# Mixer projections regrouped into uniform 512-column segments, with explicit per-group step plans for scores, turns and values

A Trainium2 kernel in Tile, reviewed for correctness before it was run.

## The reference

~~~python
import jax, jax.numpy as jnp
from jax import lax
import numpy as np
D_MODEL = 1024
BATCH = 1
SEQ = 256
DEPTH = 2
N_HEADS = 16
HEAD_DIM = 64
ATTN_DIM = N_HEADS * HEAD_DIM
ROT_DIM = HEAD_DIM // 4
ROPE_THETA = 500000.0
D_FF = 2816
FFN_RESIDUAL_WEIGHT = 0.5
N_A_LAYERS = DEPTH // 2
N_B_LAYERS = DEPTH - N_A_LAYERS
DILATION_PAIRS = ((128, 1), (512, 4), (2048, 16))
MOBA_BLOCK = 256
MOBA_TOPK = 3
MOBA_Q_CHUNK = 32
RMS_EPS = 1e-6
kernel_name = 'hybrid_dilated_moba_yoco'
def rmsnorm(x, g):
    xf = x.astype(jnp.float32)
    y = xf * lax.rsqrt(jnp.mean(xf * xf, axis=-1, keepdims=True) + RMS_EPS)
    return (y * g.astype(jnp.float32)).astype(x.dtype)
def swiglu(h, w_gate, w_up, w_down):
    return (jax.nn.silu(h @ w_gate) * (h @ w_up)) @ w_down
def partial_rotary(t, pos):
    half = ROT_DIM // 2
    inv_freq = ROPE_THETA ** (-jnp.arange(half, dtype=jnp.float32) / half)
    ang = pos.astype(jnp.float32)[:, None] * inv_freq[None, :]
    cos, sin = jnp.cos(ang), jnp.sin(ang)
    tf = t.astype(jnp.float32)
    x1, x2 = tf[..., :half], tf[..., half:ROT_DIM]
    out = jnp.concatenate([x1 * cos - x2 * sin, x1 * sin + x2 * cos, tf[..., ROT_DIM:]], axis=-1)
    return out.astype(t.dtype)
def dilated_branch(q, k, v, window, dil):
    B, H, S, Dh = q.shape
    blk = window // dil
    span = blk * dil
    s_pad = -(-S // span) * span
    L = s_pad // dil
    nb = L // blk
    def to_sub(t):
        t = jnp.pad(t, ((0, 0), (0, 0), (0, s_pad - S), (0, 0)))
        t = t.reshape(B, H, L, dil, Dh).transpose(0, 1, 3, 2, 4)
        return t.reshape(B, H, dil, nb, blk, Dh)
    qs, ks, vs = to_sub(q), to_sub(k), to_sub(v)
    def with_prev(t):
        prev = jnp.pad(t, ((0, 0), (0, 0), (0, 0), (1, 0), (0, 0), (0, 0)))[:, :, :, :-1]
        return jnp.concatenate([prev, t], axis=4)
    kk, vv = with_prev(ks), with_prev(vs)
    s = jnp.einsum('bhrnqd,bhrnkd->bhrnqk', qs, kk).astype(jnp.float32) * (HEAD_DIM ** -0.5)
    qi = jnp.arange(blk)[:, None]
    kj = jnp.arange(2 * blk)[None, :]
    diff = blk + qi - kj
    band = (diff >= 0) & (diff <= blk)
    has_prev = (jnp.arange(nb)[:, None, None] > 0) | (kj[None] >= blk)
    mask = band[None] & has_prev
    s = jnp.where(mask, s, -jnp.inf)
    m = jnp.max(s, axis=-1, keepdims=True)
    p = jnp.exp(s - m)
    l = jnp.sum(p, axis=-1, keepdims=True)
    o = jnp.einsum('bhrnqk,bhrnkd->bhrnqd', (p / l).astype(v.dtype), vv)
    lse = m + jnp.log(l)
    def from_sub(t):
        X = t.shape[-1]
        t = t.reshape(B, H, dil, L, X).transpose(0, 1, 3, 2, 4).reshape(B, H, s_pad, X)
        return t[:, :, :S]
    return from_sub(o), from_sub(lse)[..., 0]
def mixer_a(h, w_qkv, w_o, pos):
    B, S, _ = h.shape
    qkv = (h @ w_qkv).reshape(B, S, 3, N_HEADS, HEAD_DIM).transpose(2, 0, 3, 1, 4)
    q, k, v = partial_rotary(qkv[0], pos), partial_rotary(qkv[1], pos), qkv[2]
    outs, lses = [], []
    for window, dil in DILATION_PAIRS:
        o_i, lse_i = dilated_branch(q, k, v, window, dil)
        outs.append(o_i)
        lses.append(lse_i)
    wts = jax.nn.softmax(jnp.stack(lses, axis=0), axis=0)
    o = jnp.sum(wts[..., None] * jnp.stack(outs, axis=0).astype(jnp.float32), axis=0).astype(h.dtype)
    return o.transpose(0, 2, 1, 3).reshape(B, S, ATTN_DIM) @ w_o
def shared_kv(h_stream, kv_norm, kv_w, pos):
    B, S, _ = h_stream.shape
    hn = rmsnorm(h_stream, kv_norm)
    kv = (hn @ kv_w).reshape(B, S, 2, N_HEADS, HEAD_DIM).transpose(2, 0, 3, 1, 4)
    k, v = partial_rotary(kv[0], pos), kv[1]
    s_pad = -(-S // MOBA_BLOCK) * MOBA_BLOCK
    pad = ((0, 0), (0, 0), (0, s_pad - S), (0, 0))
    k_pad, v_pad = jnp.pad(k, pad), jnp.pad(v, pad)
    nb = s_pad // MOBA_BLOCK
    k_mean = jnp.mean(k_pad.reshape(B, N_HEADS, nb, MOBA_BLOCK, HEAD_DIM).astype(jnp.float32), axis=3)
    return k_pad, v_pad, k_mean.astype(k.dtype)
def mixer_b(h, w_q, w_o, k_pad, v_pad, k_mean, pos):
    B, S, _ = h.shape
    q = (h @ w_q).reshape(B, S, N_HEADS, HEAD_DIM).transpose(0, 2, 1, 3)
    q = partial_rotary(q, pos)
    nb = k_mean.shape[2]
    ksel = min(MOBA_TOPK, nb)
    k_blocks = k_pad.reshape(B, N_HEADS, nb, MOBA_BLOCK, HEAD_DIM)
    v_blocks = v_pad.reshape(B, N_HEADS, nb, MOBA_BLOCK, HEAD_DIM)
    n_chunks = S // MOBA_Q_CHUNK
    q_chunks = q.reshape(B, N_HEADS, n_chunks, MOBA_Q_CHUNK, HEAD_DIM).transpose(2, 0, 1, 3, 4)
    gather = jax.vmap(jax.vmap(lambda blocks, idx: blocks[idx]))
    scale = HEAD_DIM ** -0.5
    def chunk_attend(args):
        c, qc = args
        t = c * MOBA_Q_CHUNK + jnp.arange(MOBA_Q_CHUNK)
        own = (c * MOBA_Q_CHUNK) // MOBA_BLOCK
        gate = jnp.einsum('bhqd,bhnd->bhqn', qc, k_mean).astype(jnp.float32)
        gate = jnp.where(jnp.arange(nb) < own, gate, -jnp.inf)
        _, sel = lax.top_k(gate, ksel)
        valid = sel < own
        k_s = gather(k_blocks, sel)
        v_s = gather(v_blocks, sel)
        s_sel = jnp.einsum('bhqd,bhqnkd->bhqnk', qc, k_s).astype(jnp.float32) * scale
        s_sel = jnp.where(valid[..., None], s_sel, -jnp.inf).reshape(B, N_HEADS, MOBA_Q_CHUNK, ksel * MOBA_BLOCK)
        k_o = lax.dynamic_slice_in_dim(k_pad, own * MOBA_BLOCK, MOBA_BLOCK, axis=2)
        v_o = lax.dynamic_slice_in_dim(v_pad, own * MOBA_BLOCK, MOBA_BLOCK, axis=2)
        s_own = jnp.einsum('bhqd,bhkd->bhqk', qc, k_o).astype(jnp.float32) * scale
        causal = (own * MOBA_BLOCK + jnp.arange(MOBA_BLOCK))[None, :] <= t[:, None]
        s_own = jnp.where(causal, s_own, -jnp.inf)
        p = jax.nn.softmax(jnp.concatenate([s_sel, s_own], axis=-1), axis=-1).astype(qc.dtype)
        p_sel = p[..., :ksel * MOBA_BLOCK].reshape(B, N_HEADS, MOBA_Q_CHUNK, ksel, MOBA_BLOCK)
        p_own = p[..., ksel * MOBA_BLOCK:]
        return (jnp.einsum('bhqnk,bhqnkd->bhqd', p_sel, v_s)
                + jnp.einsum('bhqk,bhkd->bhqd', p_own, v_o))
    out = lax.map(chunk_attend, (jnp.arange(n_chunks), q_chunks))
    out = out.transpose(1, 0, 3, 2, 4).reshape(B, S, ATTN_DIM)
    return out @ w_o
def setup_inputs(seed: int = 0) -> dict:
    key = jax.random.key(seed)
    ks = jax.random.split(key, 18)
    f32 = jnp.float32
    def w(k, shape, fan_in):
        return jax.random.normal(k, shape, f32) * (fan_in ** -0.5)
    def gain(k, shape):
        return 1.0 + 0.02 * jax.random.normal(k, shape, f32)
    return {
        'x': jax.random.normal(ks[0], (BATCH, SEQ, D_MODEL), f32),
        'ffn1_norm': gain(ks[1], (DEPTH, D_MODEL)),
        'ffn1_w_gate': w(ks[2], (DEPTH, D_MODEL, D_FF), D_MODEL),
        'ffn1_w_up': w(ks[3], (DEPTH, D_MODEL, D_FF), D_MODEL),
        'ffn1_w_down': w(ks[4], (DEPTH, D_FF, D_MODEL), D_FF),
        'mix_norm': gain(ks[5], (DEPTH, D_MODEL)),
        'ffn2_norm': gain(ks[6], (DEPTH, D_MODEL)),
        'ffn2_w_gate': w(ks[7], (DEPTH, D_MODEL, D_FF), D_MODEL),
        'ffn2_w_up': w(ks[8], (DEPTH, D_MODEL, D_FF), D_MODEL),
        'ffn2_w_down': w(ks[9], (DEPTH, D_FF, D_MODEL), D_FF),
        'a_w_qkv': w(ks[10], (N_A_LAYERS, D_MODEL, 3 * ATTN_DIM), D_MODEL),
        'a_w_o': w(ks[11], (N_A_LAYERS, ATTN_DIM, D_MODEL), ATTN_DIM),
        'kv_norm': gain(ks[12], (D_MODEL,)),
        'kv_w': w(ks[13], (D_MODEL, 2 * ATTN_DIM), D_MODEL),
        'b_w_q': w(ks[14], (N_B_LAYERS, D_MODEL, ATTN_DIM), D_MODEL),
        'b_w_o': w(ks[15], (N_B_LAYERS, ATTN_DIM, D_MODEL), ATTN_DIM),
        'final_norm': gain(ks[16], (D_MODEL,)),
    }
def reference(x, ffn1_norm, ffn1_w_gate, ffn1_w_up, ffn1_w_down, mix_norm,
              ffn2_norm, ffn2_w_gate, ffn2_w_up, ffn2_w_down, a_w_qkv, a_w_o,
              kv_norm, kv_w, b_w_q, b_w_o, final_norm):
    pos = jnp.arange(x.shape[1], dtype=jnp.int32)
    h = x
    shared = None
    for layer in range(DEPTH):
        h = h + FFN_RESIDUAL_WEIGHT * swiglu(rmsnorm(h, ffn1_norm[layer]),
                                             ffn1_w_gate[layer], ffn1_w_up[layer], ffn1_w_down[layer])
        hn = rmsnorm(h, mix_norm[layer])
        if layer < N_A_LAYERS:
            h = h + mixer_a(hn, a_w_qkv[layer], a_w_o[layer], pos)
        else:
            j = layer - N_A_LAYERS
            h = h + mixer_b(hn, b_w_q[j], b_w_o[j], shared[0], shared[1], shared[2], pos)
        h = h + FFN_RESIDUAL_WEIGHT * swiglu(rmsnorm(h, ffn2_norm[layer]),
                                             ffn2_w_gate[layer], ffn2_w_up[layer], ffn2_w_down[layer])
        if layer == N_A_LAYERS - 1:
            shared = shared_kv(h, kv_norm, kv_w, pos)
    return rmsnorm(h, final_norm)
_drawn_inputs = setup_inputs
def setup_inputs(seed=0):
    import zlib
    import numpy as np
    out = dict(_drawn_inputs(seed))
    spreads = {}
    factors = {'ffn1_norm': 4.464,
     'mix_norm': 6.527,
     'ffn2_norm': 5.076,
     'kv_norm': 8.0,
     'final_norm': 2.859}
    for name, (base, spread) in spreads.items():
        noise = np.random.default_rng([zlib.crc32(name.encode()), seed]).standard_normal(out[name].shape)
        drawn = base * np.exp(spread * noise) if base else spread * noise
        out[name] = __import__('jax').numpy.asarray(drawn.astype(out[name].dtype))
    for name, factor in factors.items():
        out[name] = (out[name] * factor).astype(out[name].dtype)
    return out
~~~

## The kernel before

This version passed the check below.

~~~python
from contextlib import ExitStack
import numpy as np
import concourse.bass as bass
import concourse.tile as tile
from concourse import mybir
from concourse.masks import make_identity
from concourse._compat import with_exitstack
F32 = mybir.dt.float32
F32R = mybir.dt.float32r
AF = mybir.ActivationFunctionType
ALU = mybir.AluOpType
P = 128
S = 256
NT = S // P
D = 1024
KD = D // P
F = 2816
KF = F // P
H = 16
DH = 64
HG = 4
NG = H // HG
ROT = 16
HALF = ROT // 2
LEAD = 4
EPS = 1e-6
SCALE = DH ** -0.5
BIG = 1e30
GAINS = [("ffn1_norm", 0), ("mix_norm", 0), ("ffn2_norm", 0), ("kv_norm", None),
         ("ffn1_norm", 1), ("mix_norm", 1), ("ffn2_norm", 1)]
def shape_constants():
    inv = np.float32(500000.0) ** (-np.arange(HALF, dtype=np.float32) / np.float32(HALF))
    ang = np.arange(S, dtype=np.float32)[:, None] * inv.astype(np.float32)[None, :]
    cos, sin = np.cos(ang).astype(np.float32), np.sin(ang).astype(np.float32)
    rot = np.zeros((NT, P, 2, ROT), np.float32)
    for t in range(NT):
        c, s = cos[t * P:(t + 1) * P], sin[t * P:(t + 1) * P]
        rot[t, :, 0] = np.concatenate([c, c], axis=1)
        rot[t, :, 1] = np.concatenate([-s, s], axis=1)
    diff = np.arange(S)[:, None] - np.arange(S)[None, :]
    causal = diff >= 0
    count = np.zeros((S, S), np.float32)
    for window, dil in ((128, 1), (512, 4), (2048, 16)):
        count += causal & (diff <= window) & (diff % dil == 0)
    masks = np.zeros((2, P, 3 * P), np.float32)
    for i, c in enumerate((count, causal.astype(np.float32))):
        with np.errstate(divide="ignore"):
            m = np.where(c > 0, np.log(np.maximum(c, 1)) / SCALE, -BIG).astype(np.float32)
        masks[i, :, :P] = m[:P, :P]
        masks[i, :, P:] = m[P:]
    return rot, masks
@with_exitstack
def trunk(ctx: ExitStack, tc: tile.TileContext, a: dict, out: bass.AP):
    nc = tc.nc
    PS = bass.MemoryType.PSUM
    const = ctx.enter_context(tc.tile_pool(name="const", bufs=1))
    rawp = ctx.enter_context(tc.tile_pool(name="rawp", bufs=4))
    wp = ctx.enter_context(tc.tile_pool(name="wp", bufs=8))
    xp = ctx.enter_context(tc.tile_pool(name="xp", bufs=1))
    ap_ = ctx.enter_context(tc.tile_pool(name="ap", bufs=22))
    ep = ctx.enter_context(tc.tile_pool(name="ep", bufs=5))
    pp = ctx.enter_context(tc.tile_pool(name="pp", bufs=2))
    sp = ctx.enter_context(tc.tile_pool(name="sp", bufs=4))
    accp = ctx.enter_context(tc.tile_pool(name="accp", bufs=5, space=PS))
    trp = ctx.enter_context(tc.tile_pool(name="trp", bufs=3, space=PS))
    def atile(shape, dt=F32, name="a"):
        return ap_.tile(shape, dt, tag="a", name=name)
    def acc(name):
        return accp.tile([P, 512], F32, tag="acc", name=name)
    def flat(ap):
        return ap.rearrange("p c n -> p (c n)")
    def parts_of(hi, lo, src, scale=1.0, later=None):
        def rest():
            if isinstance(scale, float):
                nc.vector.tensor_sub(lo, src, hi.bitcast(F32))
            else:
                nc.vector.scalar_tensor_tensor(lo, src, scale, hi.bitcast(F32), op0=ALU.mult, op1=ALU.subtract)
        nc.scalar.activation(hi, src, AF.Copy, scale=scale)
        (later or (lambda call: call()))(rest)
    def etile(name, dt=F32):
        return ep.tile([P, S], dt, tag="e", name=name)
    def trt(name):
        return trp.tile([P, 512], F32, tag="tr", name=name)
    hT = const.tile([P, KD, S], F32, name="hT")
    gT = const.tile([P, len(GAINS) * KD], F32, name="gT")
    nc.scalar.dma_start(gT, a["gains"])
    early = [rawp.tile([P, 2, 1, S], F32, tag="raw", name=f"raw_0_{k}") for k in range(2)]
    for k, raw in enumerate(early):
        nc.scalar.dma_start(raw[:, 0, 0], a["ffn1_w_gate"][0][k * P:(k + 1) * P, :S])
    BF16 = mybir.dt.bfloat16
    fill = const.tile([P, 512], BF16, name="fill")
    nc.vector.memset(fill, 1.0)
    busy = trt("busy")
    for i in range(8):
        nc.tensor.matmul(busy, fill[:, :P], fill, start=True, stop=True)
    mean = const.tile([P, 1], F32, name="mean")
    nc.vector.memset(mean, 1.0 / D)
    ones = const.tile([P, P], F32, name="ones")
    nc.vector.memset(ones, 1.0)
    expo = const.tile([P, 1], F32, name="expo")
    nc.vector.memset(expo, -0.5)
    def table(func, after):
        scrap = sp.tile([P, 1], F32, tag="scrap", name="scrap")
        nc.scalar.activation(scrap, after, func, scale=0.0)
    table(AF.Silu, expo)
    ident = const.tile([P, P], F32, name="ident")
    make_identity(nc, ident)
    rot = const.tile([P, NT, 2, ROT], F32, name="rot")
    masks = const.tile([P, 2, 3 * P], F32, name="masks")
    gfin = const.tile([P, D], F32, name="gfin")
    def late_constants():
        nc.sync.dma_start(rot, a["rot"].rearrange("t p c n -> p t c n"))
        nc.sync.dma_start(masks, a["masks"].rearrange("i p n -> p i n"))
        nc.sync.dma_start(gfin, a["final_norm"].rearrange("(o d) -> o d", o=1).to_broadcast([P, D]))
    def unit(name, k, n, srcs):
        raw = rawp.tile([P, k, n], F32, tag="raw", name=f"raw_{name}")
        for dst, src in srcs:
            nc.sync.dma_start(raw if dst is None else raw[:, :, dst], src)
        return pieces_of(name, raw, k, n)
    def pieces_of(name, raw, k, n):
        pieces = []
        for j in range(0, k, 1024 // n):
            kk = min(1024 // n, k - j)
            wh = wp.tile([P, kk, n], F32R, tag="wh", name=f"wh_{name}_{j}")
            wl = wp.tile([P, kk, n], F32R, tag="wl", name=f"wl_{name}_{j}")
            r = raw[:, j:j + kk, :]
            nc.scalar.activation(wh, r, AF.Copy)
            nc.vector.tensor_sub(wl, r, wh.bitcast(F32))
            for i in range(kk):
                pieces.append((wh[:, i, :], wl[:, i, :]))
        return pieces
    def opening(wg, wu, before):
        for k, n in ((0, 1), (1, 1), (2, 2), (4, 2), (6, 2)):
            raw = early[k] if k < len(early) else rawp.tile([P, 2, n, S], F32, tag="raw", name=f"raw_0_{k}")
            wh, wl = [wp.tile([P, 2, n, S], F32R, tag=tag, name=f"{tag}_0_{k}") for tag in ("wh", "wl")]
            before(k, n)
            for i, w in list(enumerate((wg, wu)))[k < len(early):]:
                nc.sync.dma_start(raw[:, i], rows(w, k, n, 0, S))
            nc.scalar.activation(wh, raw, AF.Copy)
            nc.vector.tensor_sub(wl, raw, wh.bitcast(F32))
            for j in range(n):
                yield [(wh[:, i, j, :], wl[:, i, j, :]) for i in range(2)]
    def rows(w, k0, k, c0, n):
        return w[k0 * P:(k0 + k) * P, c0:c0 + n].rearrange("(k p) n -> p k n", p=P)
    def product(accs, xh, xl, ws, first, last):
        for ac, (wh, wl) in zip(accs, ws):
            nc.tensor.matmul(ac, xh, wh, start=first, stop=False)
        for ac, (wh, wl) in zip(accs, ws):
            nc.tensor.matmul(ac, xh, wl, start=False, stop=False)
        for ac, (wh, wl) in zip(accs, ws):
            nc.tensor.matmul(ac, xl, wh, start=False, stop=last)
    def products_t(acs, wss, xs, first, last):
        for ac, ws in zip(acs, wss):
            for i, ((wh, wl), x) in enumerate(zip(ws, xs)):
                nc.tensor.matmul(ac, wh, flat(x), start=first and i == 0, stop=False)
        for ac, ws in zip(acs, wss):
            for i, ((wh, wl), x) in enumerate(zip(ws, xs)):
                nc.tensor.matmul(ac[:, :S], wl, x[:, 0, :], start=False, stop=last and i == len(ws) - 1)
    def gain(k, gi, name, tag="x"):
        x = xp.tile([P, 2, S], F32R, tag=f"{tag}{k}", name=f"x_{name}_{k}")
        g = gT[:, gi * KD + k:gi * KD + k + 1]
        parts_of(x[:, 0, :], x[:, 1, :], hT[:, k, :], g)
        return x
    def by_token(xs):
        return [[tuple(x[:, i, t * P:(t + 1) * P] for i in range(2)) for x in xs] for t in range(NT)]
    class Norm:
        def __init__(self, gi, name):
            self.gi, self.name, self.x, self.col, self.row = gi, name, [], None, None
        def block(self, k):
            self.scale(k)
            self.square(k)
        def scale(self, k):
            self.x.append(gain(k, self.gi, self.name))
        def square(self, k):
            if k == 0:
                self.ss = sp.tile([P, S], F32, tag="ss", name=f"ss_{self.name}", bufs=1)
                nc.scalar.activation(self.ss, hT[:, k, :], AF.Square)
            else:
                sq = etile(f"sq_{self.name}_{k}")
                nc.scalar.activation(sq, hT[:, k, :], AF.Square)
                nc.gpsimd.tensor_tensor(self.ss, self.ss, sq, op=ALU.add)
        def finish(self):
            ps = trt(f"col_{self.name}")
            for t in range(NT):
                nc.tensor.matmul(ps[:, t:t + 1], self.ss[:, t * P:(t + 1) * P], mean, start=True, stop=True)
            v = sp.tile([P, NT], F32, tag="var", name=f"v_{self.name}")
            nc.vector.tensor_scalar_add(v, ps[:, :NT], EPS)
            r = sp.tile([P, NT], F32, tag="rms", name=f"c_{self.name}")
            nc.gpsimd.tensor_tensor(r, v, expo.to_broadcast([P, NT]), op=ALU.pow)
            self.col = [r[:, t:t + 1] for t in range(NT)]
        def spread(self):
            ps = trt(f"row_{self.name}")[:, :S]
            for t in range(NT):
                diag = ep.tile([P, P], F32, tag="e", name=f"diag_{self.name}_{t}")
                nc.vector.tensor_scalar_mul(diag, ident, self.col[t])
                nc.tensor.matmul(ps[:, t * P:(t + 1) * P], ones, diag, start=True, stop=True)
            self.row = sp.tile([P, S], F32, tag="row", name=f"r_{self.name}", bufs=1)
            nc.vector.tensor_copy(self.row, ps)
        def xs(self):
            return by_token(self.x)
    class Agenda:
        def __init__(self):
            self.now, self.calls = 0.0, []
        def after(self, wait, call, *args):
            self.calls.append((self.now + wait, call, args))
            self.calls.sort(key=lambda c: c[0])
        def soon(self, call):
            self.after(0.7, call)
        def run_next(self):
            at, call, args = self.calls.pop(0)
            self.now = max(self.now, at)
            call(*args)
        def run(self, steps):
            for cost in steps:
                if cost is None:
                    self.run_next()
                    continue
                self.now += cost
                while self.calls and self.calls[0][0] <= self.now:
                    self.run_next()
    class Pieces:
        def __init__(self, specs):
            self.specs, self.raws, self.parts, self.rest = specs, [], [], []
        def load(self, u):
            while len(self.raws) <= min(u, len(self.specs) - 1):
                name, k, n, srcs = self.specs[len(self.raws)]
                raw = rawp.tile([P, k, n], F32, tag="raw", name=f"raw_{name}")
                for dst, src in srcs:
                    nc.sync.dma_start(raw if dst is None else raw[:, :, dst], src)
                self.raws.append(raw)
        def split(self, i):
            end = 2 * len(self.specs)
            while len(self.parts) <= min(i, end - 1):
                m = len(self.parts)
                u, j = divmod(m, 2)
                self.load(u + 2)
                name, k, n, _ = self.specs[u]
                k //= 2
                raw = self.raws[u][:, j * k:j * k + k]
                wh, wl = [wp.tile([P, k, n], F32R, tag=tag, name=f"{tag}_{name}_{j}") for tag in ("wh", "wl")]
                nc.scalar.activation(wh, raw, AF.Copy)
                self.parts.append([(wh[:, r, :], wl[:, r, :]) for r in range(k)])
                self.rest.append(lambda wl=wl, raw=raw, wh=wh: nc.vector.tensor_sub(wl, raw, wh.bitcast(F32)))
                while len(self.rest) > (m < end - 1):
                    self.rest.pop(0)()
        def __getitem__(self, i):
            self.split(i + LEAD)
            return self.parts[i]
    def down_t(name, w, blocks, norm):
        for p in range(KD // 2):
            acs = [acc(f"dn_{name}_{2 * p + b}") for b in range(2)]
            for k0 in range(0, KF, KD):
                k = min(KD, KF - k0)
                ws = unit(f"{name}_{p}_{k0}", k, S, [(None, rows(w, k0, k, p * S, S))])
                cut = [[tuple(v[:, b * P:(b + 1) * P] for v in pair) for pair in ws] for b in range(2)]
                products_t(acs, cut, blocks[k0:k0 + k], k0 == 0, k0 + k == KF)
            for b, ac in enumerate(acs):
                d = 2 * p + b
                for half in (ac[:, :S], ac[:, S:]):
                    nc.vector.scalar_tensor_tensor(hT[:, d, :], half, 0.5, hT[:, d, :], op0=ALU.mult, op1=ALU.add)
                norm.block(d)
    def joined(ac, name):
        s = etile(f"j_{name}")
        nc.scalar.activation(s, ac[:, S:], AF.Copy)
        nc.vector.tensor_add(s, ac[:, :S], s)
        return s
    def ffn_blocks(name, wg, wu, norm, first=None, beside=()):
        blocks = []
        def both(f, pair):
            acs = [acc(f"{name}_{n}{f}") for n in "gu"]
            cols = slice(f % 2 * P, (f % 2 + 1) * P)
            products_t(acs, [[(wh[:, cols], wl[:, cols]) for wh, wl in w] for w in pair], norm.x, True, True)
            return acs
        def close(f, gate, up):
            g = joined(gate, f"{name}_g{f}")
            nc.vector.tensor_mul(g, g, norm.row)
            nc.scalar.activation(g, g, AF.Silu)
            u = joined(up, f"{name}_u{f}")
            nc.gpsimd.tensor_tensor(u, u, norm.row, op=ALU.mult)
            nc.vector.tensor_mul(g, g, u)
            x = atile([P, 2, S], F32R, name=f"act_{name}_{f}")
            parts_of(x[:, 0], x[:, 1], g)
            blocks.append(x)
        done = []
        def close_all():
            if done and norm.row is None:
                norm.spread()
            for args in done:
                close(*args)
            done.clear()
        for f in range(0, KF, 2):
            if f == 0 and first is not None:
                ws = opening(wg, wu, first)
            else:
                ws = zip(*[unit(f"{name}_{n}{f}", KD, S, [(None, rows(w, 0, KD, f * P, S))])
                           for n, w in (("g", wg), ("u", wu))])
            if f == 0:
                acs = [[(trt if i and n == "u" else acc)(f"{name}_{n}{i}") for n in "gu"] for i in range(2)]
                for k, pair in enumerate(ws):
                    for i in range(2):
                        for ac, (wh, wl) in zip(acs[i], pair):
                            cols = slice(i * P, (i + 1) * P)
                            products_t([ac], [[(wh[:, cols], wl[:, cols])]], norm.x[k:k + 1], k == 0, k == KD - 1)
                if first is not None:
                    for k in range(KD - 2, KD):
                        norm.square(k)
                if norm.col is None:
                    norm.finish()
                done += [(i, *acs[i]) for i in range(2)]
                continue
            pair = list(zip(*ws))
            for call in beside[f // 2 - 1:f // 2]:
                call()
            for i in (f, f + 1):
                acs = both(i, pair)
                close_all()
                done.append((i, *acs))
        close_all()
        return blocks
    def ffn(name, layer, which, norm, after, first=None, beside=()):
        wg, wu, wd = (a[f"ffn{which}_w_{n}"][layer] for n in ("gate", "up", "down"))
        blocks = ffn_blocks(name, wg, wu, norm, first, beside)
        if which == 1:
            table(AF.Exp, blocks[-1][:, 0, 0:1].bitcast(F32))
        down_t(name, wd, blocks, after)
    def down_last(name, w, nk, blocks, h, weight, part, after, tail=4):
        accs = [[acc(f"dn_{name}_{t}_{c}") for c in range(2)] for t in range(NT)]
        held = []
        def cut(ws, cols):
            return tuple(w[:, cols] for w in ws)
        halves = [slice(c * 512, (c + 1) * 512) for c in range(2)]
        for u in range(nk // 2):
            for i, ws in enumerate(unit(f"{name}_{u}", 2, D, [(None, rows(w, 2 * u, 2, 0, D))])):
                k = 2 * u + i
                if k < nk - tail:
                    for t in range(NT):
                        product(accs[t], *blocks[t][k], [cut(ws, half) for half in halves], k == 0, False)
                else:
                    held.append((k, ws))
        for t in range(NT):
            for c, half in enumerate(halves):
                n = 512 if (t, c) != (1, 1) else S
                for k, ws in held:
                    product([accs[t][c][:, :n]], *blocks[t][k], [cut(ws, slice(half.start, half.start + n))], False,
                            k == nk - 1)
                nc.vector.scalar_tensor_tensor(h[t][c], accs[t][c], weight, h[t][c], op0=ALU.mult, op1=ALU.add)
                part(t, slice(half.start, half.start + n))
            if t:
                end = acc(f"dn_{name}_end")[:, :S]
                for k, ws in held:
                    product([end], *blocks[t][k], [cut(ws, slice(D - S, D))], k == nk - tail, k == nk - 1)
                hc = h[1][1][:, S:]
                nc.vector.scalar_tensor_tensor(hc, end, weight, hc, op0=ALU.mult, op1=ALU.add)
                part(t, slice(D - S, D), True)
            after(t)
    def out_t(name, pieces, base, blocks, norm, tail=3):
        accs = [acc(f"ot_{name}_{i}") for i in range(KD // 2)]
        def step(i, k, ws):
            wh, wl = ws
            for j in range(2):
                d = slice((2 * i + j) * P, (2 * i + j + 1) * P)
                ac = accs[i][:, j * S:(j + 1) * S]
                hi, lo = blocks[k][:, 0, :], blocks[k][:, 1, :]
                nc.tensor.matmul(ac, wh[:, d], hi, start=k == 0 and j == 0, stop=False)
                nc.tensor.matmul(ac, wh[:, d], lo, start=False, stop=False)
                nc.tensor.matmul(ac, wl[:, d], hi, start=False, stop=k == KD - 1 and j == 1)
        for k in range(KD - tail):
            ws = pieces[base + k][0]
            while len(blocks) <= k:
                yield None
            for i in range(KD // 2):
                step(i, k, ws)
                yield 0.72
        held = [(k, pieces[base + k][0]) for k in range(KD - tail, KD)]
        while len(blocks) < KD:
            yield None
        for i in range(KD // 2):
            for k, ws in held:
                step(i, k, ws)
            for j in range(2):
                d = 2 * i + j
                nc.vector.tensor_add(hT[:, d, :], accs[i][:, j * S:(j + 1) * S], hT[:, d, :])
                norm.scale(d)
        for d in range(KD):
            norm.square(d)
    def rotate(v, t, name):
        n = v.shape[1]
        cs = rot[:, t, 0:1, :].to_broadcast([P, n, ROT])
        sn = rot[:, t, 1:2, :].to_broadcast([P, n, ROT])
        ta = sp.tile([P, n, ROT], F32, tag="rota", name=f"ra_{name}", bufs=2)
        tb = sp.tile([P, n, ROT], F32, tag="rotb", name=f"rb_{name}", bufs=2)
        nc.vector.tensor_mul(ta, v[:, :, :ROT], cs)
        nc.vector.tensor_mul(tb[:, :, :HALF], v[:, :, HALF:ROT], sn[:, :, :HALF])
        nc.vector.tensor_mul(tb[:, :, HALF:], v[:, :, :HALF], sn[:, :, HALF:])
        nc.vector.tensor_add(v[:, :, :ROT], ta, tb)
    def attention(agenda, operands, mask, name, blocks):
        segs = [slice(t * P, t * P + (t + 1) * P) for t in range(NT)]
        owns = [slice(i * DH, (i + 1) * DH) for i in range(2)]
        sms, pTs = {}, {}
        def scores(p):
            g, b = divmod(p, HG // 2)
            (hi, lo), _ = operands(g)
            ps = [trt(f"s_{name}{p}_{i}") for i in range(2)]
            for t, seg in enumerate(segs):
                for n, (q, k) in enumerate(((hi, hi), (hi, lo), (lo, hi))):
                    for i, own in enumerate(owns):
                        nc.tensor.matmul(ps[i][:, seg], q[own, b, t, :],
                                         k[own, 2 + b].rearrange("p t n -> p (t n)")[:, :(t + 1) * P],
                                         start=n == 0, stop=n == 2)
            nm = sp.tile([P, 2, NT], F32, tag="nm", name=f"nm_{name}{p}")
            ls = sp.tile([P, 2, NT], F32, tag="ls", name=f"ls_{name}{p}")
            for i in range(2):
                sm = sms[p, i] = atile([P, 3 * P], name=f"sm_{name}{p}_{i}")
                for t, seg in enumerate(segs):
                    nc.vector.tensor_tensor_reduce(sm[:, seg], ps[i][:, seg], mask[:, seg], scale=-SCALE, scalar=3e38,
                                                   op0=ALU.add, op1=ALU.min, accum_out=nm[:, i, t:t + 1])
                agenda.after(0.7 + 0.7 * i, soften, sm, nm[:, i], ls[:, i], p >= H // 2 - 2)
        def soften(sm, nm, ls, last):
            for t, seg in enumerate(segs):
                nc.scalar.activation(sm[:, seg], sm[:, seg], AF.Exp, bias=nm[:, t:t + 1], scale=-1.0,
                                     accum_out=ls[:, t:t + 1])
            agenda.after(1.3, scale, sm, ls, nc.vector if last else nc.gpsimd)
        def scale(sm, ls, engine):
            nc.vector.reciprocal(ls, ls)
            for t, seg in enumerate(segs):
                engine.tensor_scalar(sm[:, seg], sm[:, seg], ls[:, t:t + 1], None, op0=ALU.mult)
        def turn(p, i):
            tr = trt(f"pt_{name}{p}_{i}")[:, :3 * P]
            for n in range(3):
                nc.tensor.transpose(tr[:, n * P:(n + 1) * P], sms[p, i][:, n * P:(n + 1) * P], ident)
            pT = pTs[p, i] = pp.tile([P, 2, 3 * P], F32R, tag="pT", name=f"pT_{name}{p}_{i}")
            parts_of(pT[:, 0], pT[:, 1], tr, later=agenda.soon)
        def values(p):
            g, b = divmod(p, HG // 2)
            po = acc(f"po_{name}{p}")
            s = etile(f"o_{name}{p}")
            vs = operands(g)[1]
            acs = [po[:, i * S:(i + 1) * S] for i in range(2)]
            for i, ac in enumerate(acs):
                pT = pTs[p, i]
                v0, v1 = [flat(v[:, 2 * b + i]) for v in vs]
                for n in range(2):
                    nc.tensor.matmul(ac, v0, pT[:, n, :S], start=n == 0, stop=False)
                for n in range(2):
                    nc.tensor.matmul(ac[:, P:], v1, pT[:, n, S:], start=False, stop=n == 1)
            for own, ac in zip(owns, acs):
                nc.scalar.activation(s[own], ac[DH:], AF.Copy)
            agenda.soon(lambda: close(p, s, acs))
        def close(p, s, acs):
            for own, ac in zip(owns, acs):
                nc.vector.tensor_add(s[own], ac[:DH], s[own])
            x = atile([P, 2, S], F32R, name=f"oT_{name}{p}")
            agenda.soon(lambda: parts_of(x[:, 0], x[:, 1], s, later=agenda.soon))
            agenda.after(1.5, arrived, x)
        def arrived(x):
            blocks.append(x)
            if len(blocks) == KD:
                table(AF.Silu, x[:, 0, 0:1].bitcast(F32))
        return scores, turn, values
    def mixer(name, segs, wo, mask, after):
        n = HG * DH
        blocks, turns, qks, vss = [], {}, {}, {}
        specs = []
        for g in range(NG):
            for norm, x, parts in segs(g):
                k = 2048 // (n * len(parts))
                for k0 in range(0, KD, k):
                    specs.append((f"{''.join(p[0] for p in parts)}{name}{g}_{k0}", k, n * len(parts),
                                  [(slice(i * n, i * n + n), rows(w, k0, k, c0 + g * n, n))
                                   for i, (_, w, c0) in enumerate(parts)]))
        base = 2 * len(specs)
        specs += [(f"{name}o_{u}", 2, D, [(None, rows(wo, 2 * u, 2, 0, D))]) for u in range(KD // 2)]
        pieces = Pieces(specs)
        agenda = Agenda()
        scores, turn, values = attention(agenda, lambda g: (qks[g], vss[g]), mask, name, blocks)
        def turn_in(g, t):
            if t == 0:
                qks[g] = [ap_.tile([P, 4, NT, P], F32R, tag=f"qk{i}", name=f"qk{i}_{name}{g}", bufs=2) for i in "hl"]
            s = turns[g, t].rearrange("p a b -> p (a b)")
            tr = trt(f"qt_{name}{g}_{t}")
            for k in range(4):
                nc.tensor.transpose(tr[:, k * P:(k + 1) * P], s[:, k * P:(k + 1) * P], ident)
            parts_of(*[x[:, :, t, :] for x in qks[g]], tr.rearrange("p (k n) -> p k n", n=P), later=agenda.soon)
            if t == NT - 1:
                p = 2 * g
                for wait, call, args in ((3.0, scores, (p,)), (8.0, scores, (p + 1,)), (11.0, turn, (p, 0)),
                                         (12.3, turn, (p, 1)), (15.0, values, (p,)), (17.0, turn, (p + 1, 0)),
                                         (18.2, turn, (p + 1, 1)), (20.7, values, (p + 1,))) if g < NG - 1 else (
                                         (3.0, scores, (p,)), (4.8, scores, (p + 1,)), (9.8, turn, (p, 0)),
                                         (10.6, turn, (p, 1)), (11.7, turn, (p + 1, 0)), (12.5, turn, (p + 1, 1)),
                                         (13.0, values, (p,)), (14.3, values, (p + 1,))):
                    agenda.after(wait, call, *args)
        def evacuate(g, t, r, ac, parts, missing):
            if (g, t) not in turns:
                turns[g, t] = atile([P, 2 * HG, DH], name=f"rt_{name}{g}_{t}")
            kinds = [kind for kind, _, _ in parts]
            if kinds[-1] == "v":
                v = atile([P, HG, 2, DH], F32R, name=f"vs_{name}{g}_{t}")
                vss.setdefault(g, []).append(v)
                src = ac[:, (len(kinds) - 1) * n:]
                parts_of(v[:, :, 0], v[:, :, 1], src.rearrange("p (j d) -> p j d", d=DH), r, later=agenda.soon)
                kinds.pop()
            if kinds:
                slots = turns[g, t][:, 0 if kinds[0] == "q" else HG:HG if kinds[-1] == "q" else 2 * HG]
                nc.scalar.activation(flat(slots), ac[:, :len(kinds) * n], AF.Copy, scale=r)
                missing.difference_update(kinds)
                if not missing:
                    agenda.soon(lambda: rotate(turns[g, t], t, f"{name}{g}_{t}"))
                    agenda.after(3.2, turn_in, g, t)
        def projections():
            i = 0
            for g in range(NG):
                missing = [{"q", "k"} for t in range(NT)]
                for norm, x, parts in segs(g):
                    wide = n * len(parts)
                    label = "".join(p[0] for p in parts)
                    if wide == 512:
                        acs = [acc(f"{label}_{name}{g}_{t}") for t in range(NT)]
                    else:
                        ac = acc(f"{label}_{name}{g}")
                        acs = [ac[:, t * n:(t + 1) * n] for t in range(NT)]
                    k = 1024 // wide
                    for k0 in range(0, KD, 2 * k):
                        for t in range(NT):
                            for kk in range(k0, k0 + 2 * k):
                                w = pieces[i + (kk - k0) // k][kk % k]
                                product([acs[t]], *x[t][kk], [w], kk == 0, kk == KD - 1)
                                yield 0.68 if wide == 512 else 0.36
                            if norm.col is None and k0 + 2 * k == KD:
                                norm.finish()
                            if k0 + 2 * k == KD and wide == 512:
                                evacuate(g, t, norm.col[t], acs[t], parts, missing[t])
                        i += 2
                    if wide < 512:
                        for t in range(NT):
                            evacuate(g, t, norm.col[t], acs[t], parts, missing[t])
        agenda.run(projections())
        agenda.run(out_t(f"{name}o", pieces, base, blocks, after))
    def first(k, n):
        nc.sync.dma_start(hT[:, k:k + n, :], a["xT"][:, k:k + n, :])
        for i in range(k, k + n):
            n0.scale(i)
        for i in range(k - 2, k - 2 + n):
            if i >= 0:
                n0.square(i)
    n0, n1, n2 = Norm(0, "n0"), Norm(1, "n1"), Norm(2, "n2")
    n3, n5, n6 = Norm(4, "n3"), Norm(5, "n5"), Norm(6, "n6")
    ffn("f10", 0, 1, n0, n1, first)
    late_constants()
    xs = n1.xs()
    w = a["a_w_qkv"][0]
    mixer("a", lambda g: [(n1, xs, [("q", w, 0), ("k", w, H * DH)]), (n1, xs, [("v", w, 2 * H * DH)])],
          a["a_w_o"][0], masks[:, 0, :], n2)
    ffn("f20", 0, 2, n2, n3)
    kx = []
    ffn("f11", 1, 1, n3, n5, beside=[lambda k=k: kx.append(gain(k, 3, "kx", "kx")) for k in range(KD)])
    wq = ("q", a["b_w_q"][0], 0)
    wk, wv = ("k", a["kv_w"], 0), ("v", a["kv_w"], H * DH)
    xkv, xq = by_token(kx), n5.xs()
    def segs_b(g):
        if g < NG - 1:
            return [(n3, xkv, [wk, wv]), (n5, xq, [wq])]
        return [(n3, xkv, [wk]), (n5, xq, [wq]), (n3, xkv, [wv])]
    mixer("b", segs_b, a["b_w_o"][0], masks[:, 1, :], n6)
    blocks = ffn_blocks("f21", a["ffn2_w_gate"][1], a["ffn2_w_up"][1], n6)
    h = [[xp.tile([P, 512], F32, tag=f"kx{2 * t + c}", name=f"h_{t}_{c}") for c in range(2)] for t in range(NT)]
    for t in range(NT):
        for c in range(2):
            tr = trt(f"h_{t}_{c}")
            for k in range(4):
                nc.tensor.transpose(tr[:, k * P:(k + 1) * P], hT[:, 4 * c + k, t * P:(t + 1) * P], ident)
            nc.scalar.activation(h[t][c], tr, AF.Copy)
    parts = [[], []]
    outs = [[None, None] for t in range(NT)]
    def finish_part(t, cols, last=False):
        n = cols.stop - cols.start
        part = sp.tile([P, 1], F32, tag="ssqf", name=f"ssq_{t}_{cols.start}", bufs=5)
        junk = atile([P, 512], name=f"sq_{t}_{cols.start}")[:, :n]
        c, o = divmod(cols.start, 512)
        src = h[t][c][:, o:o + n]
        if last:
            nc.vector.tensor_tensor_reduce(junk, src, src, scale=1.0 / D, scalar=total(t), op0=ALU.mult, op1=ALU.add,
                                           accum_out=part)
            parts[t] = [part]
        else:
            nc.scalar.activation(junk, src, AF.Square, scale=D ** -0.5, accum_out=part)
            parts[t].append(part)
        if o == 0:
            outs[t][c] = atile([P, 512], name=f"out_{t}_{c}")
        nc.vector.tensor_mul(outs[t][c][:, o:o + n], src, gfin[:, cols])
    def total(t):
        v = sp.tile([P, 1], F32, tag="varf", name=f"var_{t}")
        nc.gpsimd.tensor_scalar(v, parts[t][0], parts[t][1], EPS, op0=ALU.add, op1=ALU.add)
        for part in parts[t][2:]:
            nc.gpsimd.tensor_tensor(v, v, part, op=ALU.add)
        return v
    def finish(t):
        v = total(t) if len(parts[t]) > 1 else parts[t][0]
        r = sp.tile([P, 1], F32, tag="rmsf", name=f"rms_{t}")
        nc.gpsimd.tensor_tensor(r, v, expo, op=ALU.pow)
        nc.scalar.activation(outs[t][0], outs[t][0], AF.Copy, scale=r)
        nc.vector.tensor_scalar_mul(outs[t][1], outs[t][1], r)
        for c in range(2):
            (nc.scalar, nc.sync)[c].dma_start(out[0, t * P:(t + 1) * P, c * 512:(c + 1) * 512], outs[t][c])
    down_last("f21_d", a["ffn2_w_down"][1], KF,
              [[tuple(x[:, i, t * P:(t + 1) * P] for i in range(2)) for x in blocks] for t in range(NT)],
              h, 0.5, finish_part, finish)
_INS = ["ffn1_w_gate", "ffn1_w_up", "ffn1_w_down", "ffn2_w_gate", "ffn2_w_up", "ffn2_w_down",
        "a_w_qkv", "a_w_o", "kv_w", "b_w_q", "b_w_o", "final_norm"]
def kernel(**inputs):
    import concourse.bacc as bacc
    from concourse.bass_utils import run_bass_kernel_spmd
    nc = bacc.Bacc("TRN2", target_bir_lowering=False, num_devices=1, dynamic_dma_scratch_size=1024)
    rot, masks = shape_constants()
    x = np.asarray(inputs["x"])[0]
    xT = x.T.reshape(KD, P, S).transpose(1, 0, 2)
    rows = [np.asarray(inputs[n] if layer is None else inputs[n][layer]) for n, layer in GAINS]
    gains = np.concatenate([g.reshape(KD, P) for g in rows]).T
    arrays, args = {}, {}
    for name, v in [(n, inputs[n]) for n in _INS] + [("xT", xT), ("gains", gains), ("rot", rot), ("masks", masks)]:
        v = np.ascontiguousarray(v)
        arrays[f"in_{name}_dram"] = v
        args[name] = nc.dram_tensor(f"in_{name}_dram", v.shape, mybir.dt.from_np(v.dtype), kind="ExternalInput").ap()
    out = nc.dram_tensor("out_0_dram", (1, S, D), F32, kind="ExternalOutput").ap()
    with tile.TileContext(nc) as tc:
        trunk(tc, args, out)
    r = run_bass_kernel_spmd(nc, [arrays], core_ids=[0])
    return r.results[0]["out_0_dram"]
~~~

## The change

Every projection segment of both mixers becomes 512 columns wide, so each one holds two full accumulators and streams weights in the same 4x512 units. Segments are now listed explicitly: q and k together, v for two head groups at once, or in layer B k/v pairs and double-width q, k and v. A `heads` table records where each group's q and k landed, and a group is turned once both are present. Per-group plans give the delays for scores, turns and values, so the attention work of the last groups overlaps the final v segment and the output projection.

~~~diff
--- before.py
+++ after.py
@@ -456,85 +456,74 @@
             blocks.append(x)
             if len(blocks) == KD:
                 table(AF.Silu, x[:, 0, 0:1].bitcast(F32))
         return scores, turn, values
-    def mixer(name, segs, wo, mask, after):
+    def mixer(name, segs, plan, wo, mask, after):
         n = HG * DH
-        blocks, turns, qks, vss = [], {}, {}, {}
+        blocks, heads, qks, vss = [], {}, {}, {}
         specs = []
-        for g in range(NG):
-            for norm, x, parts in segs(g):
-                k = 2048 // (n * len(parts))
-                for k0 in range(0, KD, k):
-                    specs.append((f"{''.join(p[0] for p in parts)}{name}{g}_{k0}", k, n * len(parts),
-                                  [(slice(i * n, i * n + n), rows(w, k0, k, c0 + g * n, n))
-                                   for i, (_, w, c0) in enumerate(parts)]))
+        for i, (norm, x, parts) in enumerate(segs):
+            ends = [0]
+            for part in parts:
+                ends.append(ends[-1] + part[3])
+            for k0 in range(0, KD, 4):
+                specs.append((f"{''.join(part[0] for part in parts)}{name}{i}_{k0}", 4, ends[-1],
+                              [(slice(at, at + c), rows(w, k0, 4, c0, c)) for at, (_, w, c0, c, _) in zip(ends, parts)]))
         base = 2 * len(specs)
         specs += [(f"{name}o_{u}", 2, D, [(None, rows(wo, 2 * u, 2, 0, D))]) for u in range(KD // 2)]
         pieces = Pieces(specs)
         agenda = Agenda()
-        scores, turn, values = attention(agenda, lambda g: (qks[g], vss[g]), mask, name, blocks)
+        scores, turn, values = attention(agenda, lambda g: (qks[g], vss.get(g)), mask, name, blocks)
+        def turns(p):
+            for i in range(2):
+                turn(p, i)
         def turn_in(g, t):
             if t == 0:
                 qks[g] = [ap_.tile([P, 4, NT, P], F32R, tag=f"qk{i}", name=f"qk{i}_{name}{g}", bufs=2) for i in "hl"]
-            s = turns[g, t].rearrange("p a b -> p (a b)")
             tr = trt(f"qt_{name}{g}_{t}")
-            for k in range(4):
-                nc.tensor.transpose(tr[:, k * P:(k + 1) * P], s[:, k * P:(k + 1) * P], ident)
+            for i, kind in enumerate("qk"):
+                s = heads[kind, g, t].rearrange("p a b -> p (a b)")
+                for k in range(2):
+                    at = (2 * i + k) * P
+                    nc.tensor.transpose(tr[:, at:at + P], s[:, k * P:(k + 1) * P], ident)
             parts_of(*[x[:, :, t, :] for x in qks[g]], tr.rearrange("p (k n) -> p k n", n=P), later=agenda.soon)
             if t == NT - 1:
-                p = 2 * g
-                for wait, call, args in ((3.0, scores, (p,)), (8.0, scores, (p + 1,)), (11.0, turn, (p, 0)),
-                                         (12.3, turn, (p, 1)), (15.0, values, (p,)), (17.0, turn, (p + 1, 0)),
-                                         (18.2, turn, (p + 1, 1)), (20.7, values, (p + 1,))) if g < NG - 1 else (
-                                         (3.0, scores, (p,)), (4.8, scores, (p + 1,)), (9.8, turn, (p, 0)),
-                                         (10.6, turn, (p, 1)), (11.7, turn, (p + 1, 0)), (12.5, turn, (p + 1, 1)),
-                                         (13.0, values, (p,)), (14.3, values, (p + 1,))):
-                    agenda.after(wait, call, *args)
-        def evacuate(g, t, r, ac, parts, missing):
-            if (g, t) not in turns:
-                turns[g, t] = atile([P, 2 * HG, DH], name=f"rt_{name}{g}_{t}")
-            kinds = [kind for kind, _, _ in parts]
-            if kinds[-1] == "v":
-                v = atile([P, HG, 2, DH], F32R, name=f"vs_{name}{g}_{t}")
-                vss.setdefault(g, []).append(v)
-                src = ac[:, (len(kinds) - 1) * n:]
-                parts_of(v[:, :, 0], v[:, :, 1], src.rearrange("p (j d) -> p j d", d=DH), r, later=agenda.soon)
-                kinds.pop()
-            if kinds:
-                slots = turns[g, t][:, 0 if kinds[0] == "q" else HG:HG if kinds[-1] == "q" else 2 * HG]
-                nc.scalar.activation(flat(slots), ac[:, :len(kinds) * n], AF.Copy, scale=r)
-                missing.difference_update(kinds)
-                if not missing:
-                    agenda.soon(lambda: rotate(turns[g, t], t, f"{name}{g}_{t}"))
+                for wait, step, p in plan[g]:
+                    agenda.after(wait, {"s": scores, "t": turns, "v": values}[step], p)
+        def evacuate(i, t, r, ac, parts):
+            at, turned = 0, []
+            wide = sum(c for kind, _, _, c, _ in parts if kind != "v")
+            if wide:
+                rt = atile([P, wide // DH, DH], name=f"rt_{name}{i}_{t}")
+                nc.scalar.activation(flat(rt), ac[:, :wide], AF.Copy, scale=r)
+                agenda.soon(lambda: rotate(rt, t, f"{name}{i}_{t}"))
+            for kind, _, _, c, first in parts:
+                for j in range(c // n):
+                    src = ac[:, at:at + n]
+                    if kind == "v":
+                        v = atile([P, HG, 2, DH], F32R, name=f"vs_{name}{first + j}_{t}")
+                        vss.setdefault(first + j, []).append(v)
+                        parts_of(v[:, :, 0], v[:, :, 1], src.rearrange("p (j d) -> p j d", d=DH), r, later=agenda.soon)
+                    else:
+                        heads[kind, first + j, t] = rt[:, at // DH:at // DH + HG]
+                        turned.append(first + j)
+                    at += n
+            for g in sorted(set(turned)):
+                if ("q", g, t) in heads and ("k", g, t) in heads:
                     agenda.after(3.2, turn_in, g, t)
         def projections():
-            i = 0
-            for g in range(NG):
-                missing = [{"q", "k"} for t in range(NT)]
-                for norm, x, parts in segs(g):
-                    wide = n * len(parts)
-                    label = "".join(p[0] for p in parts)
-                    if wide == 512:
-                        acs = [acc(f"{label}_{name}{g}_{t}") for t in range(NT)]
-                    else:
-                        ac = acc(f"{label}_{name}{g}")
-                        acs = [ac[:, t * n:(t + 1) * n] for t in range(NT)]
-                    k = 1024 // wide
-                    for k0 in range(0, KD, 2 * k):
-                        for t in range(NT):
-                            for kk in range(k0, k0 + 2 * k):
-                                w = pieces[i + (kk - k0) // k][kk % k]
-                                product([acs[t]], *x[t][kk], [w], kk == 0, kk == KD - 1)
-                                yield 0.68 if wide == 512 else 0.36
-                            if norm.col is None and k0 + 2 * k == KD:
+            for i, (norm, x, parts) in enumerate(segs):
+                acs = [acc(f"{''.join(part[0] for part in parts)}_{name}{i}_{t}") for t in range(NT)]
+                for k0 in range(0, KD, 4):
+                    for t in range(NT):
+                        for k in range(k0, k0 + 4):
+                            w = pieces[4 * i + k // 2][k % 2]
+                            product([acs[t]], *x[t][k], [w], k == 0, k == KD - 1)
+                            yield 0.68
+                        if k0 + 4 == KD:
+                            if norm.col is None:
                                 norm.finish()
-                            if k0 + 2 * k == KD and wide == 512:
-                                evacuate(g, t, norm.col[t], acs[t], parts, missing[t])
-                        i += 2
-                    if wide < 512:
-                        for t in range(NT):
-                            evacuate(g, t, norm.col[t], acs[t], parts, missing[t])
+                            evacuate(i, t, norm.col[t], acs[t], parts)
         agenda.run(projections())
         agenda.run(out_t(f"{name}o", pieces, base, blocks, after))
     def first(k, n):
         nc.sync.dma_start(hT[:, k:k + n, :], a["xT"][:, k:k + n, :])
@@ -547,22 +536,31 @@
     n3, n5, n6 = Norm(4, "n3"), Norm(5, "n5"), Norm(6, "n6")
     ffn("f10", 0, 1, n0, n1, first)
     late_constants()
     xs = n1.xs()
-    w = a["a_w_qkv"][0]
-    mixer("a", lambda g: [(n1, xs, [("q", w, 0), ("k", w, H * DH)]), (n1, xs, [("v", w, 2 * H * DH)])],
+    w, n = a["a_w_qkv"][0], HG * DH
+    qk = [(n1, xs, [("q", w, g * n, n, g), ("k", w, H * DH + g * n, n, g)]) for g in range(NG)]
+    v = [(n1, xs, [("v", w, 2 * H * DH + g * n, 2 * n, g)]) for g in (0, 2)]
+    def steps(g, *at):
+        return [(wait, step, 2 * g + i) for wait, step, i in zip(at, "sstvtv", (0, 1, 0, 0, 1, 1))]
+    def ending(at):
+        return [(at + 2.6 * i + wait, step, 4 + i) for i in range(4) for wait, step in ((0.0, "t"), (2.3, "v"))]
+    mixer("a", [qk[0], v[0], qk[1], qk[2], qk[3], v[1]],
+          [steps(0, 3.0, 8.0, 11.0, 13.8, 16.5, 19.3), steps(1, 3.0, 8.0, 11.0, 13.8, 16.5, 19.3), steps(2, 4.0, 9.2),
+           steps(3, 2.4, 5.0) + ending(7.6)],
           a["a_w_o"][0], masks[:, 0, :], n2)
     ffn("f20", 0, 2, n2, n3)
     kx = []
     ffn("f11", 1, 1, n3, n5, beside=[lambda k=k: kx.append(gain(k, 3, "kx", "kx")) for k in range(KD)])
-    wq = ("q", a["b_w_q"][0], 0)
-    wk, wv = ("k", a["kv_w"], 0), ("v", a["kv_w"], H * DH)
     xkv, xq = by_token(kx), n5.xs()
-    def segs_b(g):
-        if g < NG - 1:
-            return [(n3, xkv, [wk, wv]), (n5, xq, [wq])]
-        return [(n3, xkv, [wk]), (n5, xq, [wq]), (n3, xkv, [wv])]
-    mixer("b", segs_b, a["b_w_o"][0], masks[:, 1, :], n6)
+    wq, wkv = a["b_w_q"][0], a["kv_w"]
+    kv = [(n3, xkv, [("k", wkv, g * n, n, g), ("v", wkv, H * DH + g * n, n, g)]) for g in range(2)]
+    q = [(n5, xq, [("q", wq, g * n, 2 * n, g)]) for g in (0, 2)]
+    k2, v2 = [(n3, xkv, [(kind, wkv, c0 + 2 * n, 2 * n, 2)]) for kind, c0 in (("k", 0), ("v", H * DH))]
+    mixer("b", [kv[0], q[0], kv[1], k2, q[1], v2],
+          [steps(0, 3.0, 8.0, 11.0, 13.8, 17.0, 19.8), steps(1, 4.0, 9.8, 12.4, 15.2, 17.9, 20.7), [],
+           steps(2, 2.2, 4.3) + steps(3, 6.4, 8.5) + ending(10.4)],
+          a["b_w_o"][0], masks[:, 1, :], n6)
     blocks = ffn_blocks("f21", a["ffn2_w_gate"][1], a["ffn2_w_up"][1], n6)
     h = [[xp.tile([P, 512], F32, tag=f"kx{2 * t + c}", name=f"h_{t}_{c}") for c in range(2)] for t in range(NT)]
     for t in range(NT):
         for c in range(2):
~~~

## The check

The check is the build for the chip, then a run in the instruction-level simulator with its race detector on. The run must end, and the outputs must be finite and agree with the reference within bounds. The ways it can end:

A. it passes
B. a data race: two accesses to the same memory (SBUF, PSUM or DRAM) that nothing orders, a PSUM bank conflict among them
C. a semaphore race: a wait that different increments can meet, or an increment or clear that is not ordered with a wait and can change what the wait sees
D. deadlock or hang: instructions wait on each other for ever, whether the build finds the cycle, the simulator stops, or the run times out
E. NaN or inf turns up in an output or on the way
F. wrong values: finite, but they differ from the reference by more than the check allows
G. a read of memory that was never written or still holds another tile's data, or an access out of bounds
H. the build refuses the kernel: no space, an operand or instruction that the hardware rules do not allow, or a check of the builder such as low-precision accumulation
I. the chip stops the program with an error

## The review, before the run

**Indexing.** Each segment makes two specs of `k=4, n=512`, so four pieces of two row blocks. `pieces[4 * i + k // 2][k % 2]` matches that, and `base` is 24 in both mixers. Column ranges are right: v in A covers 2048–2560 and 2560–3072, and `k2` and `v2` cover 512–1024 and 1536–2048. Non-v parts always come first, so `rt[:, at // DH:at // DH + HG]` stays inside `rt`. In `turn_in`, q lands in columns 0–255 and k in 256–511, as `scores` expects.

**Triggering.** In B, a k-only or q-only arrival schedules no `turn_in` until its partner exists, and each (g, t) is turned once. Rotation (+0.7) precedes `turn_in` (+3.2). The lambda captures only evacuate's own `rt`, `t` and `i`.

**Plans.** Both plans contain s, t and v for p = 0..7, so `run_next` never pops an empty list. Values run in p order, so `blocks` matches the rows of `wo`.

**Agenda order.** The hazard is `arrived` (+1.5) running before the low part of `x` is written.
- On the 0.68 grid this does happen: 0.7 rounds up to two steps. Those blocks (p = 0..3) are finished long before `out_t` reads them.
- In `out_t` the grid is 0.72, so the high part falls at +0.72, the low part at +1.44 and arrival at +2.16.
- A: projections end at 65.28, and v4..v7 run at about 68.16, 70.32, 73.2 and 76.08. Block 7 arrives at 78.96, before the k=4 steps end at 79.68.
- B: v7 runs at 78.96 and closes at 79.68. The `None` steps then give high 80.38, low 81.08 and arrived 81.18, which is in order.

**Reads before writes.** Scores lead their turns by about 7.8 or more, against at most 4.7 for soften plus scale. The low part of pT is due within 1.4 of the turn's planned time, and values follow at +2.3 or later. `vss[2]` and `vss[3]` are complete at 65.28 with low parts by 66.0. The first value that needs them is at 68.16 (A) or 71.04 (B).

**Slots, in program order.**
- Tag `a` (22): the peak is about 16 (8 sm, 4 vs, 4 oT), plus a few rt tiles.
- `qkh`/`qkl` (2): never above two. In A, `turn_in(2,0)` and s3 overlap at 44.2 with qk[1] and qk[2] live.
- `pT` (2): each values(p) precedes turns(p+1), including in `ending` (2.3 < 2.6).
- `acc` (5): four output accumulators plus one `po`. The last v accumulator is released by 66.0, before the first late `po`.
- `wp` (8): six pieces live, as before.

**Least trusted place: `trp`, three banks.** `turns` now holds two banks until its low-part subtractions. In B, t3 runs at 54.4 with those subtractions due at 55.1. `turn_in(2,0)` and `turn_in(3,0)` run at 55.08, so four tiles are live in program order. The fourth must wait for a t3 bank. Its release needs only t3's `tensor_sub`, whose pT tile is already allocated and whose inputs are written. That work does not depend on the blocked transposes, so the scheduler can run it first and no cycle forms. Elsewhere the count stays at three, for example `turn_in(1,0)` with s1.

**PSUM accumulation.** Each projection accumulator has its own bank, with start at k=0 and stop at k=7. `values` and `out_t` keep their flags. The Trainium skill's PSUM page says a first matmul clears written bits over the whole bank, and no two open groups share a bank here except `out_t`'s halves, which start only at j=0.

**Space and numerics.** The `a` tile maximum is still 2048 bytes, and the hi/lo split and k order are the same. `n3.col` and `n5.col` are both live, within the four `rms` slots. The x and kx tiles are reused only after their last segment.

Chances: A 89%, B 1%, C 1%, D 4%, E 1%, F 1%, G 2%, H 1%, I 0%.

Forecast: A

## The result

The version passed the check. It also gave the right result on a Trainium2 chip.

## Why

The `Agenda` clock only sets the order in which the code issues calls. Tile then orders each reader after the writes issued before it. So the plan numbers must put every writer ahead of its reader in code order, and the slots must not form a cycle. The pass agrees with both. No variant with a part left out is shown, so the counts below come from the code.

**Early reads.** A segment takes 16 steps of 0.68. In layer B, segment 4 brings q for groups 2 and 3 and evacuates at 51.68 and 54.4. `agenda.after(3.2, turn_in, g, t)` therefore issues both second turns at 57.8. `sorted(set(turned))` puts group 2 first, but both second turns are issued on this one step, ahead of the 2.2 delay, which is why `plan[2]` can be empty and `plan[3]` can carry the scores of both groups. The low parts of qk fall due at 58.5 and are issued at 59.16. The first score, `steps(2, 2.2, 4.3)`, is due at 60.0. Calls that fall on one step run in order of due time, so a delay below 0.7 would have let scores read the low halves before their write (not run).

**Softmax before transpose.** Each score precedes its transposes by 8 or more in the plans. `soften` and `scale` are issued within about 4 of the score's due time. A transpose issued between `soften` and `scale` would have read unnormalised values, finite but wrong (not run).

**Values that arrive late.** In layer A, `scores(4)` is due at 50.92, but `vss[2]` first appears at 62.56. `vss.get(g)` is what permits this; `vss[g]` would have raised a KeyError while the kernel was being built. `values(4)` is issued at 68.16, after the last v low part at 66.0.

**The tail.** In layer B, `values(7)` is issued at 78.96 and its close at 79.68, the last timed step of `out_t`. The `None` steps then run the high part at 80.38, the low part at 81.08 and `arrived` at 81.18. The margin is 0.1. If `arrived` came first, `while len(blocks) < KD` would end and the low half would never be issued (not run).

**PSUM groups.** Every segment is now 512 wide, so `acs` holds one whole bank per token tile. That matters because t=0 and t=1 alternate in halves of four k. If both shared a bank, t=1's start would clear the written bits of t=0's open sum, and t=0's second half would overwrite it. The old 256-wide path shared a bank safely because it ran all eight k of one t first.

**Slots.** `turns(p)` takes both `pT` slots. `ending` places `values(p)` at +2.3 and the next `turns` at +2.6. They can land on one clock step, as at 68.16 in layer A, but the sort keeps values first.

The three `trp` banks are the tightest place. In layer B, two `pt` tiles are taken at 54.4, and their subtractions, due at 55.1, are issued at 55.76. The two `qt` tiles of `turn_in(2, 0)` and `turn_in(3, 0)` come at 55.08. In code order the waiter, the transposes of the fourth tile, stands before the holder's last reads, the `tensor_sub` calls on the `pt` tiles. Those subtractions need only the `pt` tiles and `pT` tiles already written, nothing from the waiter. They can go first, and the build found no deadlock.

The evidence does not show whether the fourth tile stalled, what order the scheduler chose, or whether the regrouping is faster.

## On a chip

A simulator pass does not by itself show that the chip's real timing, PSUM bank accesses and leftover accumulation bits behave as modelled; the Trainium skill's PSUM page says those bits persist from earlier kernels and that colliding accesses to one bank and quadrant raise an error. Here the code opens each accumulation with a start matmul, except `out_t`'s second halves, which follow a start in the same bank. The result states that the kernel was right on a Trainium2 chip, which closes the question for that run only.

## The review in hindsight

The forecast was right. What decided it was replaying the agenda with real numbers instead of judging the delays by eye: "The `None` steps then give high 80.38, low 81.08 and arrived 81.18, which is in order." The same replay found the one moment with four `trp` tiles for three banks. The review then asked whether the holder's last reads depended on the waiter; they do not, since the `tensor_sub` calls use only tiles already written.

One thin spot: the review gave no margin for the qk low parts before the first scores of groups 2 and 3, where layer B's plan leaves 2.2 against the 0.7 at which those parts fall due. It also passed over the change to `vss.get(g)`, which both layers need because some scores of the last two groups precede their v. Both hold.

## What to carry to other kernels

When a hand-written plan of delays sets the order in which code is issued, replay it on its real step grid and check that every deferred write, low halves included, is issued before its reader and before the loop that drains the plan can end. Where more tiles than slots are live in code order, name the instruction that frees the slot and check that it needs nothing from the one that waits. When accumulations that write the same quadrants are interleaved and each has its own start matmul, give each open sum its own PSUM bank, since a start matmul clears the written bits of the whole bank in the quadrants it writes.
